# A change to a kernel

A Trainium2 kernel in raw Bass. Each change is traced through the code before it is run; then its result is given, and at the end why.

## The inputs

From the reference program:

~~~python
D_MODEL = 1024
BATCH = 1
SEQ = 256
DEPTH = 2
CTX_LEN = 256
GRID_W = 64
CONV_DIM = 512
CONV_K = 31
NA_HEADS = 8
HEAD_DIM = 64
NA_DIM = NA_HEADS * HEAD_DIM
NA_KH_MAX = 8
NA_KW = 16
ROPE_THETA = 10000.0
FFN_DIM = 2816
FFN_CONV_K = 3
N_BRANCH = 2
EPS = 1e-6
GLU_END = 2 * CONV_DIM
QKV_END = GLU_END + 3 * NA_DIM
IN_DIM = QKV_END + N_BRANCH * D_MODEL
N_META = 16
A_HEAD_DIM = 64
A_W = D_MODEL // 2
A_HEADS = A_W // A_HEAD_DIM
IDX_HEADS = 8
IDX_DIM = 64
TOPK_MAX = 256
B_HEAD_DIM = 64
B_HALF = B_HEAD_DIM // 2
B_W = D_MODEL // 4
B_HEADS = B_W // B_HEAD_DIM
C_HEAD_DIM = 64
C_W = D_MODEL // 4
C_HEADS = C_W // C_HEAD_DIM
RET_CHUNK = 128
ROPE_BASE = 10000.0
REL_BUCKETS = 32
REL_MAX_DIST = 128
D_FF = 4 * D_MODEL
Q_BLOCK = 128
IN_SIZES = (A_W, A_W, A_W, IDX_HEADS * IDX_DIM, IDX_DIM, IDX_HEADS, B_W, B_W, B_W, C_W, C_W, C_W, C_W)
IN_COLS = sum(IN_SIZES)
_first_inputs = second_inputs
_narrow_inputs = second_inputs
_drawn_inputs = setup_inputs
def setup_inputs(seed=0):
    out = dict(first_inputs(seed))
    for name, value in second_inputs(seed + 1).items():
        if name != "x":
            out[name + "_2"] = value
    return out
def setup_inputs(seed=0):
    import zlib
    import numpy as np
    out = dict(_drawn_inputs(seed))
    spreads = {}
    factors = {'na_rpb': 4.416, 'diff_lambda_2': 3.727}
    for name, (base, spread) in spreads.items():
        noise = np.random.default_rng([zlib.crc32(name.encode()), seed]).standard_normal(out[name].shape)
        drawn = base * np.exp(spread * noise) if base else spread * noise
        out[name] = jnp.asarray(drawn.astype(out[name].dtype))
    for name, factor in factors.items():
        out[name] = (out[name] * factor).astype(out[name].dtype)
    return out
~~~

## The kernel

This version passes the check below. Parts that the changes do not touch are left out, as marked.

~~~python
import math
from contextlib import ExitStack
import concourse.bass as bass
import numpy as np
from concourse import mybir
F32 = mybir.dt.float32
F32R = mybir.dt.float32r
ALU = mybir.AluOpType
ACT = mybir.ActivationFunctionType
AXX = mybir.AxisListType.X
P = 128
D = 1024
DC = D // P
SEQ = 256
CTX = 256
DEPTH = 2
# ... lines 17 to 19 left out
GRID_W = 64
# ... lines 21 to 24 left out
HD = 64
QC = HEADS * HD // P
FF_C = 2816 // P
RPB_PAD = 128
T_BOTH = SEQ + CTX
META = 16
T2 = SEQ + META
TOPK = 64
A_HEADS = 8
IDX_HEADS = 8
B_HEADS = 4
C_HEADS = 4
FF2_C = 4 * D // P
N1, N2, N0 = META + P, T2, META
S1, S2, S0 = 0, N1, N1 + N2
# ... lines 40 to 42 left out
RING = 4
# ... lines 44 to 53 left out
N_SLABS = DEPTH * (L1_SLABS + L2_SLABS)
# ... lines 55 to 66 left out
PRM2_N = _n
# ... lines 68 to 75 stand in the diff
TAB_N = _n
def lambda_init(layer):
    return 0.8 - 0.6 * math.exp(-0.3 * layer)
def build(nc, A, out, marks):
# ... lines 80 to 93 left out
    def done(name, key, by=1):
        s = sem(GROUP.get(name, name))
        counts[GROUP.get(name, name)] += by
        assert (name, key) not in seen, (name, key)
        seen[name, key] = counts[GROUP.get(name, name)]
        return s, by
    def again(name, n):
        counts[name] += n
    def after(name, key, plus=0):
        at_ = SAME.get(name, name)
        return sem(GROUP.get(at_, at_)), marks.get((name, key), 1) + plus
    with ctx:
        top = [16512]
        def at(name, shape, dt, offset):
            t = nc.alloc_sbuf_tensor_at(name, [P, *shape], dt, offset=offset)
            return t[(slice(None),) * (len(shape) + 1)]
        def sb(name, shape, dt=F32):
            n = int(np.prod(shape)) * 4
            t = at(name, shape, dt, top[0])
            top[0] += -(-n // 32) * 32
            assert top[0] <= nc.sbuf_usable_end, name
            return t
        bank = [ctx.enter_context(nc.psum_tensor(f"bank{i}", [P, 512], F32)) for i in range(8)]
        lin, aux = bank[0:4], bank[4:8]
# ... lines 118 to 124 stand in the diff
        cvec = sb("cvec", [DC, 2])
        cth = sb("cth", [DC, 2])
# ... lines 127 to 131 left out
        eps = sb("eps", [8])
        sq = sb("sq", [2, 512])
        nb_at = top[0]
        nb = sb("nb", [4, 512])
        nt, nr = nb[:, 0:2, :], nb[:, 2:4, :]
        work = top[0]
# ... lines 138 to 146 left out
        glu_t = at("glu_t", [2, 512], F32, work)
        dn_hi = at("dn_hi", [2, 512], F32R, nb_at)
# ... lines 149 to 156 stand in the diff
        h_at = top[0]
        h_hi = sb("h_hi", [DC, T_BOTH], F32R)
# ... lines 159 to 172 left out
        V = sb("V", [4, 512])
# ... lines 174 to 182 left out
        end1 = top[0]
        cos1, sin1, win = tab1[:, 0:SEQ], tab1[:, SEQ:2 * SEQ], tab1[:, 2 * SEQ:2 * SEQ + GRID_W]
        o = h_at
# ... lines 186 to 197 stand in the diff
        o = g_at
        pj = at("pj", [L2_FRONT, T2], F32, o)
        V2 = at("V2", [3, 1024], F32, o + L2_FRONT * T2 * 4)
# ... lines 201 to 204 left out
        o_lo = at("o_lo", [DC, T2], F32R, o + DC * T2 * 4)
# ... lines 206 to 215 stand in the diff
        bc_r = pj[:, QCR:QCR + 4, :]
        vec = at("vec", [VLEN], F32, cv_at)
# ... lines 218 to 227 stand in the diff
            a, b = PRM1[name]
# ... lines 229 to 233 left out
        first = {}
        n = 0
        for kind, size in (("l1", L1_SLABS), ("l2", L2_SLABS)):
# ... lines 237 to 240 left out
        def streams(ap, layer, lo=0, hi=SEQ):
# ... lines 242 to 261 left out
        def unit_steps(t, others):
            steps = []
# ... lines 264 to 271 left out
        L2_PLAN = [("slab", c) for c in range(KI, QCR)] + [("wi", 0)]
        for n, c in enumerate(range(QCR, QB)):
            L2_PLAN += [("slab", c), ("index", 2 * n), ("index", 2 * n + 1)]
        for q in range(4):
# ... lines 276 to 289 stand in the diff
            if st[0] in ("slab", "vals"):
# ... lines 291 to 296 stand in the diff
            return slice(META if layer and not key else 0, T2)
# ... lines 298 to 301 left out
        def l2_bank(step):
            at_ = L2_AT[step[0], step[1], 0] if step[0] == "vals" else L2_AT[step]
            return at_ % 4
# ... lines 305 to 313 left out
        def _(sp):
# ... lines 315 to 382 left out
            for layer in range(DEPTH):
# ... lines 384 to 393 left out
                if layer == 0:
                    up_slab = gate + 4 * DC
                    loads(up_slab + 1)
                    sp.wait_ge(*after("merged", (0, DC - 1)))
                    tb = A["tables"]
                    sp.dma_start(oneh[0:32, 0, :], tb[0:32, TAB["onehot"][0]:TAB["onehot"][1]]).then_inc(*done("vec_in", 0, 16))
                    sp.dma_start(oneh[0:12, 1, :], tb[0:12, TAB["vmask"][0]:TAB["vmask"][1]]).then_inc(*done("vec_in", 1, 16))
                    sp.dma_start(relb[0:32, :], A["rel_bias"]).then_inc(*done("vec_in", 2, 16))
# ... lines 402 to 404 left out
                else:
                    down_slab = first["l2", 0] - FF_C
                    loads(down_slab + 7)
# ... lines 408 to 429 stand in the diff
            for r in range(2):
# ... lines 431 to 433 left out
            for c in range(DC):
                sp.wait_ge(*after("out_ready", c))
                sp.dma_start(out[c * P:(c + 1) * P, :], nb[:, c % 4, 0:SEQ]).then_inc(*done(f"stored{c % 4}", c, 16))
            for c in range(DC - 4, DC):
                sp.wait_ge(*after(f"stored{c % 4}", c))
# ... lines 439 to 441 left out
        def _(pool):
            def rest(q, it=None):
                plus = 0 if it is None else it * 8
                pool.wait_ge(sem("w_hi_ready"), q + 1 + plus)
                s = q % RING
                for p in range(LO_PIECES):
# ... lines 448 to 459 stand in the diff
            def round_weights(q, it=None):
# ... lines 461 to 469 left out
                    nxt[0] += 1
# ... lines 471 to 477 stand in the diff
            act.dma_start(tab1[:, :], tb[:, TAB["cos1"][0]:TAB["win"][1]]).then_inc(*done("tab1_in", 0, 16))
            act.dma_start(prm2[:, :, :], A["prm2"]).then_inc(*done("const2_in", 0, 16))
            act.dma_start(fin_g[:, :, :], A["fin_g"]).then_inc(*done("const2_in", 1, 16))
            act.wait_ge(*after("const_in", 1))
            act.activation(cth[:, :, :], cvec[:, :, :], ACT.Tanh, scale=0.5).then_inc(*done("c_tanh", 0))
            def ada_copy(g):
                act.wait_ge(sem("ada_slab_read"), ADA_GROUP * ADA_UNIT * (g + 1))
# ... lines 485 to 492 stand in the diff
                        ahead(slab + c)
# ... lines 494 to 497 left out
                    dst = rinv[:, 0:T] if not summed and c == 0 else sq[:, c % 2, 0:T]
                    act.activation(dst, X_[:, c, 0:T], ACT.Square).then_inc(*done("norm_sq", (tag, c)))
# ... lines 500 to 709 left out
            def network2(layer):
# ... lines 711 to 715 left out
                ahead(s)
# ... lines 717 to 727 stand in the diff
                        ahead(s + L2_AT[step])
# ... lines 729 to 735 stand in the diff
                            copy(pj[:, c, cols], ps, scale=scale).then_inc(*done("p2_out", (layer, c)))
                    elif kind == "vals":
                        ahead(s + L2_AT[step])
                        if step[2] == 3:
                            for tt in range(3):
                                n = P if tt else META
# ... lines 742 to 747 stand in the diff
                            act.wait_ge(*after("index_sum", (layer, k - 2)))
                        act.activation(relu2[:, k % 2, :], aux[k % 2][:, 0:N1 + N2], ACT.Relu)\
                            .then_inc(*done("index_relu", (layer, k)))
                    elif kind == "S" and UNITS[k][0] != "c":
# ... lines 752 to 756 left out
                        for t, (lo, n) in enumerate(tiles2(layer)):
                            m = 3 * (k % 3) + t
                            act.activation(p2[:, k % 3, lo:lo + n], aux[k % 2][:, lo:lo + n], ACT.Exp,
                                           bias=small[:, m:m + 1], accum_out=small[:, 9 + m:10 + m])\
                                .then_inc(*done("exp2", (layer, k, t)))
                    elif kind == "T" and UNITS[k][0] != "c" and UNITS[k][0::2] != ("b", 0):
# ... lines 763 to 770 stand in the diff
                        r = slice((h % 2) * HD, (h % 2) * HD + HD)
                        if name == "a":
                            dst = o_hi[r, h // 2, cols2(layer)]
                        else:
                            dst = bc_raw[r, h // 2 + (2 if name == "c" else 0), cols2(layer)]
                        copy(dst, aux[3][r, cols2(layer)]).then_inc(*done("unit_out", (layer, k)))
                    elif kind == "bc_square":
                        act.wait_ge(*after("gate2", (layer, GC + 1)))
                        act.wait_ge(*after("unit_out", (layer, C_HEADS + 2 * B_HEADS - 1)))
# ... lines 780 to 788 stand in the diff
                    elif kind == "mix" and k == 0:
# ... lines 790 to 792 left out
                for c in range(DC):
# ... lines 794 to 799 left out
                    dst = ff_sum if c == 0 else sq[:, c % 2, 0:T2]
                    act.activation(dst, H[:, c, :], ACT.Square).then_inc(*done("norm_sq", (tag, c)))
# ... lines 802 to 846 left out
        def _(pe):
            readers = {}
            def claim(b):
                if b in readers:
                    pe.wait_ge(*after(*readers.pop(b)))
# ... lines 852 to 1181 left out
            def network2(layer):
# ... lines 1183 to 1189 left out
                for step in L2_PLAN:
                    kind, k = step[0:2]
                    if kind == "slab":
# ... lines 1193 to 1195 left out
                        else:
                            chunk(s + L2_AT[step], l2_bank(step), T2, u_hi, u_lo, (layer, "p2", k), reader,
                                  t0=cols2(layer, is_key(k)).start)
                        if QCR < k < QB:
                            rope2(layer, k - 1)
                    elif kind == "vals":
# ... lines 1202 to 1204 left out
                        for j in range(2):
                            kk = 2 * q + j
                            wh, wl = (w[:, i % RING, j * 512:(j + 1) * 512] for w in (w_hi, w_lo))
                            for tt in range(3):
# ... lines 1209 to 1211 left out
                                t0 = 0 if tt == 0 else META + (tt - 1) * P
                                a, al = (x[:, kk, t0:t0 + P] for x in (u_hi, u_lo))
# ... lines 1214 to 1219 left out
                        if q == 3:
                            for tt in range(3):
# ... lines 1222 to 1243 stand in the diff
                            .then_inc(*done("index_dot", (layer, k)))
                        readers[4 + k % 2] = ("index_relu", (layer, k))
# ... lines 1246 to 1248 left out
                        turn2(layer, k)
# ... lines 1250 to 1261 stand in the diff
                for m in range(RING - 1):
# ... lines 1263 to 1319 left out
            def mix2(layer, s, m, ks):
# ... lines 1321 to 1326 left out
                elif m == 0:
                    pe.wait_ge(*after("unit_lo", (layer, A_HEADS - 1)))
# ... lines 1329 to 1334 left out
            def scores2(layer, t):
                name, h, c = UNITS[t]
                r = slice((h % 2) * HD + 32 * c, (h % 2) * HD + 32 * c + (32 if name == "b" else HD))
                Q, K = {"a": (QA, KA), "b": (QB, KB), "c": (QCR, KCR)}[name]
                q, kk = pj[r, Q + h // 2, :], pj[r, K + h // 2, :]
# ... lines 1340 to 1352 stand in the diff
                o = aux[t % 2]
                pe.matmul(o[:, S1:S1 + N1], q[:, META:META + P], kk[:, 0:N1], start=True, stop=True)
                mm = pe.matmul(o[:, S2:S2 + N2], q[:, META + P:T2], kk[:, 0:N2], start=True, stop=True)
                if layer == 0:
                    mm = pe.matmul(o[:, S0:S0 + N0], q[:, 0:P], kk[:, 0:N0], start=True, stop=True)
                mm.then_inc(*done("score2", (layer, t)))
# ... lines 1359 to 1388 stand in the diff
            pe.wait_ge(*after("c_silu", 0))
            for layer in range(DEPTH):
# ... lines 1391 to 1395 left out
        def _(dve):
            def tt(o, a, b, op):
                return dve.tensor_tensor(o, a, b, op)
            def ts(o, a, s1, op0, s2=None, op1=None):
                if op1 is None:
                    return dve.tensor_scalar(o, a, s1, None, op0)
                return dve.tensor_scalar(o, a, s1, s2, op0, op1)
            def stt(o, a, s, b, op0, op1):
                return dve.scalar_tensor_tensor(out=o, in0=a, scalar=s, in1=b, op0=op0, op1=op1)
            def inverse(ap, root, name, key):
                dve.wait_ge(*after(root, key))
                dve.reciprocal(ap, ap).then_inc(*done(name, key))
                dve.wait_ge(*after(name, key))
# ... lines 1409 to 1416 left out
                def rest(c):
                    dve.wait_ge(*after("norm_hi", (tag, c)))
                    for st, cols in streams_:
                        h = hi[:, c, cols].bitcast(F32)
                        if shift is None:
                            i = tt(lo[:, c, cols], nb[:, c % 4, cols], h, ALU.subtract)
                        else:
                            i = stt(lo[:, c, cols], nb[:, c % 4, cols], shift(c, st), h, ALU.add, ALU.subtract)
                        i.then_inc(*(done("norm_lo", (tag, c)) if st == streams_[-1][0] else done("norm_lo_part", (tag, c))))
# ... lines 1426 to 1546 left out
                def rest(h):
                    r = slice((h % 2) * HD, (h % 2) * HD + HD)
                    dve.wait_ge(*after("attn_hi", (layer, h)))
                    tt(at_lo[r, h // 2, 0:T], aux[3][r, 0:T], at_hi[r, h // 2, 0:T].bitcast(F32), ALU.subtract)\
                        .then_inc(*done("attn_lo", (layer, h)))
# ... lines 1552 to 1720 left out
            def rope2(layer, c):
# ... lines 1722 to 1724 left out
                tt(aux[1][:, cols], aux[1][:, cols], sin2[:, cols], ALU.mult).then_inc(*done("rope2_part", (layer, c)))
# ... lines 1726 to 1732 left out
                tt(src, aux[1][:, cols], src, ALU.add).then_inc(*done("rope2_out", (layer, c)))
            def biased_max(layer, t):
# ... lines 1735 to 1737 left out
                if t == C_HEADS:
                    dve.wait_ge(*after("bias2_in", (layer, len(tiles2(layer)) - 1)))
# ... lines 1740 to 1750 stand in the diff
                        .then_inc(*done("max2", (layer, t, n_)))
            def probabilities(layer, t):
                name, h, comp = UNITS[t]
                if name == "c":
                    if layer == 0:
                        dve.wait_ge(*after("tab2_in", 1))
# ... lines 1757 to 1765 stand in the diff
                dve.wait_ge(*after("exp2", (layer, t, last)))
                dve.reciprocal(small[:, 18 + m:19 + m + last], small[:, 9 + m:10 + m + last]).then_inc(*done("recip2", (layer, t)))
                dve.wait_ge(*after("recip2", (layer, t)))
                if name == "b" and comp:
                    ts(small[:, 18 + m:19 + m + last], small[:, 18 + m:19 + m + last], lam[:, 5:6], ALU.mult).then_inc(*done("recip2b", (layer, t)))
                    dve.wait_ge(*after("recip2b", (layer, t)))
                for n_, (lo, n) in enumerate(tiles2(layer)):
                    pr = p2[:, t % 3, lo:lo + n]
# ... lines 1774 to 1780 left out
            def network2(layer):
# ... lines 1782 to 1801 left out
                tt(lam[:, 4:5], lam[:, 3:4], lam[:, 2:3], ALU.subtract).then_inc(*done("lam_part", (layer, 2)))
                dve.wait_ge(*after("lam_part", (layer, 2)))
                ts(lam[:, 5:6], lam[:, 4:5], lam_i, ALU.subtract).then_inc(*done("lam_part", (layer, 3)))
                a = PRM2["dnorm"][0]
# ... lines 1806 to 1813 stand in the diff
                    dve.wait_ge(*after("unit_out", (layer, t)))
                    tt(o_lo[r, h // 2, cols2(layer)], aux[3][r, cols2(layer)], o_hi[r, h // 2, cols2(layer)].bitcast(F32), ALU.subtract)\
                        .then_inc(*done("unit_lo", (layer, h)))
                for step in VECTOR_PLAN:
# ... lines 1818 to 1827 stand in the diff
                        for t, (lo, n) in enumerate(((S1, N1), (S2, N2))):
                            w = wis[:, 8 * t + h:8 * t + h + 1]
# ... lines 1830 to 1837 left out
                        if h == IDX_HEADS - 1:
                            dve.wait_ge(*after("index_sum", (layer, h)))
                            tt(score[:, :], score[:, :], causal, ALU.add).then_inc(*done("top", (layer, 0)))
                            dve.wait_ge(*after("top", (layer, 0)))
                    elif kind == "top":
# ... lines 1843 to 1850 left out
                        if r == TOPK // 8 - 1:
                            ts(nsel[:, :], score[:, :], TAKEN / 2, ALU.is_gt, NEG, ALU.mult).then_inc(*done("selected", layer))
                            dve.wait_ge(*after("selected", layer))
                    elif kind == "slab":
                        if QCR < k < QB:
                            rope2(layer, k - 1)
                        if k >= GC:
                            dve.wait_ge(*after("p2_out", (layer, k)))
# ... lines 1859 to 1865 left out
                    elif kind == "T":
# ... lines 1867 to 1878 stand in the diff
                        else:
                            i = stt(nr[:, c % 2, cols], nt[:, c % 2, cols], par2(layer, "rnorm", c - 2), pj[:, GC + c - 2, cols],
# ... lines 1881 to 1955 left out
def shape_tables():
    t = np.zeros((P, TAB_N), np.float32)
    def put(name, v):
        a, b = TAB[name]
        t[:v.shape[0], a:b] = v
# ... lines 1961 to 1971 left out
    sel = np.zeros((P, 8))
    for g in range(4):
# ... lines 1974 to 1979 stand in the diff
    ang = np.zeros((P, SEQ), f)
# ... lines 1981 to 1997 left out
    put("causal", c)
    lg = np.log1p(-np.exp2(-5.0 - np.arange(C_HEADS)))
# ... lines 2000 to 2008 stand in the diff
    bucket = np.where(n < 16, n, np.minimum(large, 31))
    put("onehot", (bucket[None, :] == np.arange(32)[:, None]) & (dist >= 0)[None, :])
# ... lines 2011 to 2015 left out
def weight_stream(w):
    slabs = []
    def tiles(m, c0):
        return m[:, c0:c0 + P].reshape(-1, P, P).transpose(1, 0, 2).reshape(P, -1)
# ... lines 2020 to 2038 left out
    for l in range(DEPTH):
        m = w["w_in_2"][l]
        at = {"qa": 0, "ka": 512, "va": 1024, "qi": 1536, "ki": 2048, "qb": 2120, "kb": 2376, "vb": 2632,
              "qc": 2888, "kc": 3144, "vc": 3400, "gc": 3656}
        def feature(names):
# ... lines 2044 to 2050 stand in the diff
        wide(m[:, at["va"]:at["va"] + 512])
# ... lines 2052 to 2061 left out
def kernel(**inputs):
# ... lines 2063 to 2078 left out
    arrays = {
# ... lines 2080 to 2086 left out
        "fin_g": np.stack([by_feature(w["final_norm_g"]), by_feature(w["final_norm_2"])], axis=1),
        "rpb": rpb,
# ... lines 2089 to 2095 stand in the diff
        nc = bacc.Bacc("TRN2", target_bir_lowering=False, num_devices=1)
# ... lines 2097 to 2105 left out
~~~

## The check

Each version is built for the chip and then run in the instruction-level simulator with its race detector on. The run must end, and the outputs must be finite and agree with the reference within bounds. A version can fail by a data race, a semaphore race, a deadlock, NaN or inf, wrong values, a read of memory that it has not written, or a refusal by the build. The simulator fills memory that was never written with NaN and refuses most reads of bytes that still belong to an earlier tile.

## Change 1, to the kernel above

~~~diff
--- before.py
+++ after.py
@@ -68,8 +68,8 @@
 TAB = {}
 _n = 0
 for _name, _w in (("ident", P), ("ones_d", P), ("ones_c", P), ("ones_h", P), ("perm1", P), ("perm2", P),
-                  ("sel", 8), ("cos1", SEQ), ("sin1", SEQ), ("win", GRID_W),
-                  ("cos2", T2), ("sin2", T2), ("causal", N1 + N2), ("decay1", 4 * 384), ("decay0", 4 * T2),
+                  ("sel", 8), ("hsel", 16), ("cos1", SEQ), ("sin1", SEQ), ("win", GRID_W),
+                  ("cos2", T2), ("sin2", T2), ("causal", N1 + N2), ("decay", 4 * 512),
                   ("onehot", VLEN), ("vmask", VLEN)):
     TAB[_name] = (_n, _n + _w)
     _n += _w
@@ -118,7 +118,7 @@
         raw = sb("raw", [RING, SLAB])
         w_hi = sb("w_hi", [RING, SLAB], F32R)
         w_lo = sb("w_lo", [RING, SLAB], F32R)
-        cst = sb("cst", [6 * P + 8])
+        cst = sb("cst", [6 * P + 24])
         prm = sb("prm", [DEPTH, PRM1_N])
         prm2 = sb("prm2", [DEPTH, PRM2_N])
         fin_g = sb("fin_g", [2, DC])
@@ -149,8 +149,7 @@
         dn_lo = at("dn_lo", [2, 512], F32R, nb_at + 4096)
         ada_part = at("ada_part", [2, 512], F32, work + 4096)
         p2 = at("p2", [3, S_ALL], F32, work)
-        pt0 = at("pt0", [2, T2], F32, work + 5184)
-        pt1 = at("pt1", [2, 384], F32, work + 7360)
+        pt = at("pt", [2, 512], F32, work + 5184)
         relu2 = at("relu2", [2, N1 + N2], F32, work + 5184)
         x_at = top[0]
         X = sb("X", [DC, T_BOTH])
@@ -186,12 +185,10 @@
         u_hi = at("u_hi", [DC, T2], F32R, o)
         u_lo = at("u_lo", [DC, T2], F32R, o + DC * T2 * 4)
         H = at("H", [DC, T2], F32, o + 2 * DC * T2 * 4)
-        decay0 = at("decay0", [4, T2], F32, o + 3 * DC * T2 * 4)
-        assert 3 * DC * T2 * 4 + 4 * T2 * 4 <= 2 * DC * T_BOTH * 4
-        tab2 = at("tab2", [2 * T2 + N1 + N2 + 4 * 384], F32, x_at)
+        tab2 = at("tab2", [2 * T2 + N1 + N2 + 4 * 512], F32, x_at)
         cos2, sin2, causal = tab2[:, 0:T2], tab2[:, T2:2 * T2], tab2[:, 2 * T2:2 * T2 + N1 + N2]
-        decay1 = tab2[:, 2 * T2 + N1 + N2:].rearrange("p (h n) -> p h n", h=4)
-        n_tab2 = 2 * T2 + N1 + N2 + 4 * 384
+        decay = tab2[:, 2 * T2 + N1 + N2:].rearrange("p (h n) -> p h n", h=4)
+        n_tab2 = 2 * T2 + N1 + N2 + 4 * 512
         score = at("score", [N1 + N2], F32, x_at + n_tab2 * 4)
         nsel = at("nsel", [N1 + N2], F32, x_at + (n_tab2 + N1 + N2) * 4)
         assert n_tab2 + 2 * (N1 + N2) <= DC * T_BOTH
@@ -206,10 +203,9 @@
         o += 2 * DC * T2 * 4
         bias2 = at("bias2", [A_HEADS + B_HEADS, S_ALL], F32, o)
         o += (A_HEADS + B_HEADS) * S_ALL * 4
-        wi_w = at("wi_w", [2, DC, 8], F32R, o)
-        wi_r = at("wi_r", [DC, 8], F32, o + 512)
-        lamp = at("lamp", [4 * 32], F32, o + 768)
-        assert o + 1280 <= end1, (o, end1)
+        wi_t = at("wi_t", [2 * P], F32, o)
+        lamp = at("lamp", [4 * 32], F32, o + 1024)
+        assert o + 1536 <= end1, (o, end1)
         assert g_at + 2 * FF2_C * T2 * 4 <= o
         KI, QI, QCR, KCR, QB, KB, QA, KA, GC = 0, 1, 5, 7, 9, 11, 13, 17, 21
         bc_raw = pj[:, QI:QI + 4, :]
@@ -218,10 +214,12 @@
         oneh = at("oneh", [2, VLEN], F32, cv_at + VLEN * 4)
         relb = at("relb", [A_HEADS + B_HEADS], F32, cv_at + 3 * VLEN * 4)
         ff_sum = nb[:, 3, 0:T2]
+        bc_inv = sq[0:8, 0, :]
         wis, lam = small[:, 32:48], small[:, 96:104]
         ident = cst[:, 0:P]
         ones_d, ones_c, ones_h = (cst[:, i * P:(i + 1) * P] for i in (1, 2, 3))
         perm1, perm2, sel = cst[:, 4 * P:5 * P], cst[:, 5 * P:6 * P], cst[:, 6 * P:6 * P + 8]
+        hsel = cst[:, 6 * P + 8:6 * P + 24]
         by_distance = nc.dram_tensor("bias_by_distance", (A_HEADS + B_HEADS, P, VLEN), F32).ap()
         by_offset = nc.dram_tensor("rpb_by_offset", (DEPTH, HEADS, 7, GRID_W, RPB_PAD), F32).ap()
         def par(layer, name, c=None, plus=0):
@@ -276,14 +274,19 @@
             L2_PLAN += [("vals", 1, q), ("top", 2 * q), ("top", 2 * q + 1)]
         L2_PLAN += [("slab", c) for c in range(QB, QA)]
         beside = [[("slab", c)] for c in range(QA, GC)] + [[("vals", 0, q)] for q in range(4)]
-        beside += [[("slab", GC)], [("slab", GC + 1)], []]
-        beside += [[("bc_square", 0)], [("bc_root", 0), ("bc_norm", 0)]]
+        beside += [[("slab", GC)], [("slab", GC + 1)]]
+        beside += [[("bc_square", 0)], [("bc_root", 0)], [("bc_spread", 0), ("bc_norm", 0)]]
         beside += [[("bc_rest", c), ("bc_norm", c + 1)] for c in range(3)]
         beside += [[("bc_rest", 3), ("mix", 0), ("mix", 1)], [("mix", 2)]]
-        VECTOR_PLAN = list(L2_PLAN)
+        VECTOR_PLAN, SCALAR_PLAN = list(L2_PLAN), list(L2_PLAN)
         for t in range(N_UNITS + 2):
             steps = unit_steps(t, beside[t])
             L2_PLAN += steps
+            mine = {k: [st for st in steps if st[0] == k] for k in "STV"}
+            if any(st[0] in ("slab", "vals") for st in beside[t]):
+                SCALAR_PLAN += mine["V"] + mine["S"] + beside[t] + mine["T"]
+            else:
+                SCALAR_PLAN += mine["V"] + beside[t] + mine["T"] + mine["S"]
             VECTOR_PLAN += [st for k in ("T", "S", "V") for st in steps if st[0] == k] + beside[t]
         L2_AT = {}
         for st in L2_PLAN:
@@ -291,6 +294,7 @@
                 L2_AT[st] = len(L2_AT)
         assert len(L2_AT) == L2_FRONT + 8
         TILES = ((S1, N1), (S2, N2), (S0, N0))
+        CHOICE_SLAB = 18
         def tiles2(layer):
             return TILES[0:2] if layer else TILES
         def cols2(layer, key=False):
@@ -408,22 +412,17 @@
                     sp.wait_ge(*after("up_kept", layer))
                     sp.wait_ge(*after("vec_out", 0))
                     sp.dma_start(H[:, :, 0:META], A["meta"]).then_inc(*done("meta_in", 0, 16))
-                    sp.dma_start(wi_r[:, :, :], A["wi"][0]).then_inc(*done("wi_in", 0, 16))
                     sp.dma_start(lamp[:, :], A["lam"][0:1, :].to_broadcast((P, P))).then_inc(*done("lam_in", 0, 16))
-                    sp.dma_start(decay0[0:16, :, :], tb[0:16, TAB["decay0"][0]:TAB["decay0"][1]]
-                                 .rearrange("p (h n) -> p h n", h=4)).then_inc(*done("tab2_in", 0, 16))
                     for r in range(3):
                         loads(down_slab + 9 + 2 * r)
                         load_bias2(0, r)
             front = first["l2", 0]
             loads(front + 7)
             sp.wait_ge(*after("fin1", DC - 1))
-            sp.dma_start(tab2[:, :], tb[:, TAB["cos2"][0]:TAB["decay1"][1]]).then_inc(*done("tab2_in", 1, 16))
+            sp.dma_start(tab2[:, :], tb[:, TAB["cos2"][0]:TAB["decay"][1]]).then_inc(*done("tab2_in", 1, 16))
             loads(front + L2_SLABS - FF2_C)
             sp.wait_ge(*after("lam_sum", (0, 1)))
             sp.dma_start(lamp[:, :], A["lam"][1:2, :].to_broadcast((P, P))).then_inc(*done("lam_in", 1, 16))
-            sp.wait_ge(*after("wi_lo", 0))
-            sp.dma_start(wi_r[:, :, :], A["wi"][1]).then_inc(*done("wi_in", 1, 16))
             front = first["l2", 1]
             loads(front + 8)
             sp.wait_ge(*after("chunk", (0, "ff2")))
@@ -448,12 +447,27 @@
                     part = slice(p * SLAB // LO_PIECES, (p + 1) * SLAB // LO_PIECES)
                     i = pool.tensor_tensor(w_lo[:, s, part], raw[:, s, part], w_hi[:, s, part].bitcast(F32), ALU.subtract)
                 i.then_inc(sem("w_lo_ready"), 1)
-            reps = N_SLABS // 8
-            with pool.Fori(0, reps) as it:
-                for b in range(8):
-                    rest(b, it)
-            for q in range(reps * 8, N_SLABS):
-                rest(q)
+            pos = [0]
+            def rests(upto):
+                reps = (upto - pos[0]) // 8
+                if reps > 1:
+                    with pool.Fori(0, reps) as it:
+                        for b in range(8):
+                            rest(pos[0] + b, it)
+                    pos[0] += reps * 8
+                while pos[0] < upto:
+                    rest(pos[0])
+                    pos[0] += 1
+            for layer in range(DEPTH):
+                rests(first["l2", layer] + CHOICE_SLAB)
+                pool.wait_ge(*after("selected", layer))
+                for r in range(2):
+                    pool.wait_ge(*after("bias2_in", (layer, r)))
+                for h in range(A_HEADS):
+                    b = bias2[:, h, 0:N1 + N2]
+                    pool.tensor_tensor(b, b, nsel[:, :], ALU.add).then_inc(*done("bias_chosen", (layer, h)))
+                    rests(first["l2", layer] + CHOICE_SLAB + h + 1)
+            rests(N_SLABS)
         @block.scalar
         def _(act):
             nxt = [0]
@@ -471,7 +485,7 @@
             def copy(dst, src, **kw):
                 return act.activation(dst, src, ACT.Copy, **kw)
             tb = A["tables"]
-            act.dma_start(cst[:, :], tb[:, TAB["ident"][0]:TAB["sel"][1]]).then_inc(*done("const_in", 0, 16))
+            act.dma_start(cst[:, :], tb[:, TAB["ident"][0]:TAB["hsel"][1]]).then_inc(*done("const_in", 0, 16))
             act.dma_start(cvec[:, :, :], A["cvec"]).then_inc(*done("const_in", 1, 16))
             act.dma_start(X[:, :, :], A["x_in"]).then_inc(*done("x_in", 0, 16))
             act.dma_start(prm[:, :, :], A["prm1"]).then_inc(*done("prm_in", 0, 16))
@@ -485,8 +499,8 @@
                 if g >= 2:
                     act.wait_ge(*after("ada_turned", g - 2))
                 copy(ada_part[:, g % 2, :], aux[2 + g % 2][:, :]).then_inc(*done("ada_part_out", g))
-            def root(dst, mean, name, key):
-                act.activation(dst, mean, ACT.Sqrt, bias=eps[:, 0:1]).then_inc(*done(name, key))
+            def root(dst, mean, name, key, m=P):
+                act.activation(dst, mean, ACT.Sqrt, bias=eps[0:m, 0:1]).then_inc(*done(name, key))
             def norm(tag, X_, T, k_ready, summed=True, slab=None):
                 for c in range(DC):
                     if slab is not None:
@@ -717,11 +731,9 @@
                 both = [(0, slice(0, T2))]
                 norm_round((layer, 3), u_hi, None, both)
                 ahead(s + 1)
-                act.wait_ge(*after("wi_in", layer))
-                copy(wi_w[:, 0, :, :], wi_r[:, :, :]).then_inc(*done("wi_hi", layer))
                 act.wait_ge(*after("lam_sum", (layer, 1)))
                 act.activation(lam[:, 2:4], lam[:, 0:2], ACT.Exp).then_inc(*done("lam_exp", layer))
-                for step in L2_PLAN:
+                for step in SCALAR_PLAN:
                     kind, k = step[0:2]
                     if kind == "slab":
                         c = k
@@ -729,7 +741,12 @@
                         act.wait_ge(*after("chunk", (layer, "p2", c)))
                         cols = cols2(layer, is_key(c))
                         ps = lin[l2_bank(step)][:, cols]
-                        if c >= GC:
+                        if c == KI:
+                            copy(wi_t[64:72, :], lin[l2_bank(step)][64:72, META:T2]).then_inc(*done("wi_out", layer))
+                            copy(pj[0:64, c, :], ps[0:64, :]).then_inc(*done("p2_out", (layer, c)))
+                            act.wait_ge(*after("p2_out", (layer, c)))
+                            act.dma_start(pj[64:128, c, :], pj[0:64, c, :]).then_inc(*done("ki_twice", layer, 16))
+                        elif c >= GC:
                             act.activation(nt[:, c % 2, cols], ps, ACT.Tanh, scale=0.5).then_inc(*done("p2_out", (layer, c)))
                         else:
                             scale = HD ** -0.5 if QA <= c < KA or KCR <= c < QB else 32 ** -0.5 if QB <= c < KB else 1.0
@@ -742,6 +759,10 @@
                                 act.wait_ge(*after("chunk", (layer, "v2", k, tt)))
                                 copy(V2[0:n, tt, k * 512:(k + 1) * 512], lin[(l2_bank(step) + tt) % 4][0:n, :])\
                                     .then_inc(*done("v2_out", (layer, k, tt)))
+                            act.wait_ge(*after("v2_out", (layer, k, 0)))
+                            for p0 in (32, 64)[0:2 - layer]:
+                                act.dma_start(V2[p0:p0 + META, 0, k * 512:(k + 1) * 512], V2[0:META, 0, k * 512:(k + 1) * 512])\
+                                    .then_inc(*done("v2_meta", (layer, k, p0), 16))
                     elif kind == "index":
                         act.wait_ge(*after("index_dot", (layer, k)))
                         if k >= 2:
@@ -763,8 +784,7 @@
                         if k >= 2 and has_values(k - 2):
                             act.wait_ge(*after("pv2", (layer, k - 2)))
                         act.wait_ge(*after("turned2", (layer, k)))
-                        copy(pt0[0:META, k % 2, cols2(layer)], aux[k % 2][0:META, cols2(layer)]).then_inc(*done("pt2", (layer, k, 0)))
-                        copy(pt1[:, k % 2, :], aux[2][:, 0:384]).then_inc(*done("pt2", (layer, k, 1)))
+                        copy(pt[:, k % 2, :], aux[2][:, :]).then_inc(*done("pt2", (layer, k)))
                     elif kind == "V" and has_values(k):
                         name, h, _ = UNITS[k]
                         act.wait_ge(*after("pv2", (layer, k)))
@@ -780,9 +800,8 @@
                         for c in range(4):
                             act.activation(nb[:, c, cols2(layer)], bc_raw[:, c, cols2(layer)], ACT.Square).then_inc(*done("bc_sq", (layer, c)))
                     elif kind == "bc_root":
-                        for c in range(4):
-                            act.wait_ge(*after("bc_summed", (layer, c)))
-                            root(bc_r[:, c, cols2(layer)], lin[c][:, cols2(layer)], "bc_root", (layer, c))
+                        act.wait_ge(*after("bc_summed", layer))
+                        root(bc_inv[:, cols2(layer)], lin[0][0:8, cols2(layer)], "bc_root", layer, 8)
                     elif kind == "bc_rest":
                         act.wait_ge(*after("bc_normed", (layer, k)))
                         copy(o_hi[:, 4 + k, cols2(layer)], nr[:, k % 2, cols2(layer)]).then_inc(*done("bc_hi", (layer, k)))
@@ -1222,22 +1241,19 @@
                                 seen["chunk", (layer, "v2", k, tt)] = seen["slab_used", i]
                                 readers[(l2_bank(step) + tt) % 4] = ("v2_out", (layer, k, tt))
                     elif kind == "wi":
-                        pe.wait_ge(*after("wi_lo", layer))
+                        pe.wait_ge(*after("wi_out", layer))
                         claim(6)
-                        for t in range(2):
-                            for kk in range(DC):
-                                t0 = META + t * P
-                                a, al = (x[:, kk, t0:t0 + P] for x in (u_hi, u_lo))
-                                o = aux[2][:, 8 * t:8 * t + 8]
-                                pe.matmul(o, a, wi_w[:, 0, kk, :], start=kk == 0, stop=False)
-                                pe.matmul(o, al, wi_w[:, 0, kk, :], start=False, stop=False)
-                                mm = pe.matmul(o, a, wi_w[:, 1, kk, :], start=False, stop=kk == DC - 1)
+                        for i in range(2):
+                            mm = pe.matmul(aux[2][:, 8 * i:8 * i + 8], wi_t[64:72, i * P:(i + 1) * P], ident[64:72, 64:72],
+                                           start=True, stop=True)
                         mm.then_inc(*done("wi_made", layer))
-                        readers[6] = ("wi_out", layer)
+                        readers[6] = ("wi_scaled", layer)
                     elif kind == "index":
                         r = slice((k % 2) * HD, (k % 2) * HD + HD)
                         claim(4 + k % 2)
                         pe.wait_ge(*after("p2_out", (layer, QI + 3)))
+                        if k == 1:
+                            pe.wait_ge(*after("ki_twice", layer))
                         q = pj[r, QI + k // 2, :]
                         pe.matmul(aux[k % 2][:, S1:S1 + N1], q[:, META:META + P], pj[r, KI, 0:N1], start=True, stop=True)
                         pe.matmul(aux[k % 2][:, S2:S2 + N2], q[:, META + P:T2], pj[r, KI, 0:N2], start=True, stop=True)\
@@ -1250,12 +1266,21 @@
                     elif kind == "V" and has_values(k):
                         values2(layer, k)
                     elif kind == "bc_root":
+                        claim(0)
                         for c in range(4):
                             pe.wait_ge(*after("bc_sq", (layer, c)))
+                            mm = pe.matmul(lin[0][0:8, cols2(layer)], hsel[:, 6 - 2 * c:14 - 2 * c], nb[:, c, cols2(layer)], start=c == 0, stop=c == 3)
+                        mm.then_inc(*done("bc_summed", layer))
+                        readers[0] = ("bc_root", layer)
+                    elif kind == "bc_spread":
+                        pe.wait_ge(*after("bc_rinv", layer))
+                        for c in range(4):
                             claim(c)
-                            pe.matmul(lin[c][:, cols2(layer)], ones_h, nb[:, c, cols2(layer)], start=True, stop=True)\
-                                .then_inc(*done("bc_summed", (layer, c)))
-                            readers[c] = ("bc_root", (layer, c))
+                            for r in range(2):
+                                mm = pe.matmul(lin[c][r * HD:(r + 1) * HD, cols2(layer)], ident[0:8, 2 * c + r:2 * c + r + 1].to_broadcast((8, HD)),
+                                               bc_inv[:, cols2(layer)], start=True, stop=True)
+                            mm.then_inc(*done("bc_spread", (layer, c)))
+                            readers[c] = ("bc_x", (layer, c))
                     elif kind == "mix":
                         mix2(layer, s + L2_FRONT + 8, k, MIX_EARLY)
                 s += L2_FRONT + 8
@@ -1340,13 +1365,15 @@
                 if name == "c":
                     pe.wait_ge(*after("rope2_out", (layer, QB - 1)))
                     claim(4 + t % 2)
-                    pe.matmul(aux[t % 2][0:META, cols2(layer)], kk[:, 0:META], q[:, cols2(layer)], start=True, stop=True)
-                    claim(6)
-                    pe.matmul(aux[2][:, 0:256], kk[:, META:META + P], q[:, META:T2], start=True, stop=True)
-                    pe.matmul(aux[2][:, 256:384], kk[:, META + P:T2], q[:, META + P:T2], start=True, stop=True)\
+                    o = aux[t % 2]
+                    pe.matmul(o[:, 0:2 * P], kk[:, META:META + P], q[:, META:T2], start=True, stop=True)
+                    pe.matmul(o[:, 2 * P:3 * P], kk[:, META + P:T2], q[:, META + P:T2], start=True, stop=True)
+                    if layer == 0:
+                        pe.matmul(o[64:64 + META, 3 * P:3 * P + META], kk[:, 0:META], q[:, 0:META], start=True, stop=True)
+                    pe.matmul(o[0:META, 3 * P:4 * P], kk[:, 0:META], q[:, META:META + P], start=True, stop=True)
+                    pe.matmul(o[32:32 + META, 3 * P:4 * P], kk[:, 0:META], q[:, META + P:T2], start=True, stop=True)\
                         .then_inc(*done("score2", (layer, t)))
-                    readers[4 + t % 2] = ("pt2c", (layer, t, 0))
-                    readers[6] = ("pt2c", (layer, t, 1))
+                    readers[4 + t % 2] = ("pt2c", (layer, t))
                     return
                 pe.wait_ge(*after("p2_out", (layer, K + (3 if name == "a" else 1))))
                 claim(4 + t % 2)
@@ -1359,30 +1386,38 @@
                 readers[4 + t % 2] = ("exp2", (layer, t, len(tiles2(layer)) - 1))
             def turn2(layer, t):
                 pe.wait_ge(*after("prob2", (layer, t)))
-                claim(4 + t % 2)
-                pr = p2[:, t % 3, :]
-                o0 = aux[t % 2][0:META, :]
-                if layer == 0:
-                    pe.matmul(o0[:, 0:META], pr[0:META, S0:S0 + META], ident[0:META, 0:META], start=True, stop=True)
-                pe.matmul(o0[:, META:META + P], pr[:, S1:S1 + META], ident, start=True, stop=True)
-                pe.matmul(o0[:, META + P:T2], pr[:, S2:S2 + META], ident, start=True, stop=True)
                 claim(6)
-                pe.transpose(aux[2][:, 0:P], pr[:, S1 + META:S1 + META + P], ident)
-                pe.transpose(aux[2][:, P:2 * P], pr[:, S2 + META:S2 + META + P], ident)
-                pe.transpose(aux[2][:, 2 * P:3 * P], pr[:, S2 + META + P:S2 + T2], ident)\
+                pr, o = p2[:, t % 3, :], aux[2]
+                pe.transpose(o[:, 0:P], pr[:, S1 + META:S1 + META + P], ident)
+                pe.transpose(o[:, P:2 * P], pr[:, S2 + META:S2 + META + P], ident)
+                pe.transpose(o[:, 2 * P:3 * P], pr[:, S2 + META + P:S2 + T2], ident)
+                if layer == 0:
+                    pe.matmul(o[64:64 + META, 3 * P:3 * P + META], pr[0:META, S0:S0 + META], ident[0:META, 0:META], start=True, stop=True)
+                pe.matmul(o[0:META, 3 * P:4 * P], pr[:, S1:S1 + META], ident, start=True, stop=True)
+                pe.matmul(o[32:32 + META, 3 * P:4 * P], pr[:, S2:S2 + META], ident, start=True, stop=True)\
                     .then_inc(*done("turned2", (layer, t)))
-                readers[4 + t % 2] = ("pt2", (layer, t, 0))
-                readers[6] = ("pt2", (layer, t, 1))
+                readers[6] = ("pt2", (layer, t))
             def values2(layer, t):
                 name, h, _ = UNITS[t]
                 r = slice((h % 2) * HD, (h % 2) * HD + HD)
                 col = {"a": 0, "b": 512, "c": 768}[name] + h * HD
                 claim(7)
-                pe.wait_ge(*after("pt2c" if name == "c" else "pt2", (layer, t, 1)))
+                pe.wait_ge(*after("pt2c" if name == "c" else "pt2", (layer, t)))
                 pe.wait_ge(*after("v2_out", (layer, 0 if name == "a" else 1, 2)))
-                pe.matmul(aux[3][r, cols2(layer)], V2[0:META, 0, col:col + HD], pt0[0:META, t % 2, cols2(layer)], start=True, stop=False)
-                pe.matmul(aux[3][r, META:T2], V2[:, 1, col:col + HD], pt1[:, t % 2, 0:256], start=False, stop=False)
-                pe.matmul(aux[3][r, META + P:T2], V2[:, 2, col:col + HD], pt1[:, t % 2, 256:384], start=False, stop=True)\
+                if t in (0, C_HEADS + 2 * B_HEADS):
+                    pe.wait_ge(*after("v2_meta", (layer, 0 if name == "a" else 1, 32 if layer else 64)))
+                o, pr = aux[3][r, :], pt[:, t % 2, :]
+                if layer == 0:
+                    pe.matmul(o[:, 0:META], V2[64:64 + META, 0, col:col + HD], pr[64:64 + META, 3 * P:3 * P + META], start=True, stop=True)\
+                        .then_inc(*done("pv2_part", (layer, t, 0)))
+                pe.matmul(o[:, META:T2], V2[:, 1, col:col + HD], pr[:, 0:2 * P], start=True, stop=False)
+                if layer == 0:
+                    pe.wait_ge(*after("pv2_part", (layer, t, 0)))
+                pe.matmul(o[:, META:META + P], V2[0:META, 0, col:col + HD], pr[0:META, 3 * P:4 * P], start=False, stop=False)\
+                    .then_inc(*done("pv2_part", (layer, t, 1)))
+                pe.matmul(o[:, META + P:T2], V2[:, 2, col:col + HD], pr[:, 2 * P:3 * P], start=False, stop=False)
+                pe.wait_ge(*after("pv2_part", (layer, t, 1)))
+                pe.matmul(o[:, META + P:T2], V2[32:32 + META, 0, col:col + HD], pr[32:32 + META, 3 * P:4 * P], start=False, stop=True)\
                     .then_inc(*done("pv2", (layer, t)))
                 readers[7] = ("unit_lo", (layer, h)) if name == "a" else ("unit_out", (layer, t))
             pe.wait_ge(*after("const_in", 1))
@@ -1740,11 +1775,10 @@
                 dve.wait_ge(*after("score2", (layer, t)))
                 n_all = sum(n for _, n in tiles2(layer))
                 s = aux[t % 2][:, 0:n_all]
+                if name == "a":
+                    dve.wait_ge(*after("bias_chosen", (layer, h)))
                 tt(s, s, bias2[:, h if name == "a" else A_HEADS + h, 0:n_all], ALU.add).then_inc(*done("biased2", (layer, t)))
                 dve.wait_ge(*after("biased2", (layer, t)))
-                if name == "a":
-                    tt(s[:, 0:N1 + N2], s[:, 0:N1 + N2], nsel[:, :], ALU.add).then_inc(*done("chosen2", (layer, t)))
-                    dve.wait_ge(*after("chosen2", (layer, t)))
                 for n_, (lo, n) in enumerate(tiles2(layer)):
                     m = 3 * (t % 3) + n_
                     dve.tensor_reduce(small[:, m:m + 1], aux[t % 2][:, lo:lo + n], AXX, ALU.max, negate=True)\
@@ -1757,9 +1791,7 @@
                     dve.wait_ge(*after("score2", (layer, t)))
                     if t >= 2:
                         dve.wait_ge(*after("pv2", (layer, t - 2)))
-                    tt(pt0[0:META, t % 2, cols2(layer)], aux[t % 2][0:META, cols2(layer)], decay0[0:META, h, cols2(layer)], ALU.mult)\
-                        .then_inc(*done("pt2c", (layer, t, 0)))
-                    tt(pt1[:, t % 2, :], aux[2][:, 0:384], decay1[:, h, :], ALU.mult).then_inc(*done("pt2c", (layer, t, 1)))
+                    tt(pt[:, t % 2, :], aux[t % 2][:, :], decay[:, h, :], ALU.mult).then_inc(*done("pt2c", (layer, t)))
                     return
                 m = 3 * (t % 3)
                 last = len(tiles2(layer)) - 1
@@ -1806,8 +1838,6 @@
                 ts(prm2[:, layer, a:a + 1], prm2[:, layer, a:a + 1], 1.0 - lam_i, ALU.mult).then_inc(*done("lam_part", (layer, 4)))
                 a = PRM2["rnorm"][0]
                 ts(prm2[:, layer, a:a + 2], prm2[:, layer, a:a + 2], 0.5, ALU.mult).then_inc(*done("lam_part", (layer, 5)))
-                dve.wait_ge(*after("wi_hi", layer))
-                tt(wi_w[:, 1, :, :], wi_r[:, :, :], wi_w[:, 0, :, :].bitcast(F32), ALU.subtract).then_inc(*done("wi_lo", layer))
                 def unit_rest(t):
                     h = UNITS[t][1]
                     r = slice((h % 2) * HD, (h % 2) * HD + HD)
@@ -1818,10 +1848,10 @@
                     kind, k = step[0:2]
                     if kind == "wi":
                         dve.wait_ge(*after("wi_made", layer))
-                        ts(wis, aux[2][:, 0:16], IDX_HEADS ** -0.5 * 64 ** -0.5, ALU.mult).then_inc(*done("wi_out", layer))
+                        ts(wis, aux[2][:, 0:16], IDX_HEADS ** -0.5 * 64 ** -0.5, ALU.mult).then_inc(*done("wi_scaled", layer))
                         if layer == 0:
                             dve.wait_ge(*after("tab2_in", 1))
-                        dve.wait_ge(*after("wi_out", layer))
+                        dve.wait_ge(*after("wi_scaled", layer))
                     elif kind == "index":
                         h = k
                         dve.wait_ge(*after("index_relu", (layer, h)))
@@ -1867,12 +1897,13 @@
                         probabilities(layer, k)
                     elif kind == "V" and UNITS[k][0] == "a":
                         unit_rest(k)
+                    elif kind == "bc_root":
+                        inverse(bc_inv[:, cols2(layer)], "bc_root", "bc_rinv", layer)
                     elif kind == "bc_norm":
                         c = k
-                        dve.wait_ge(*after("bc_root", (layer, 3)))
                         cols = cols2(layer)
-                        inverse(bc_r[:, c, cols], "bc_root", "bc_rinv", (layer, c))
-                        tt(nt[:, c % 2, cols], bc_raw[:, c, cols], bc_r[:, c, cols], ALU.mult).then_inc(*done("bc_x", (layer, c)))
+                        dve.wait_ge(*after("bc_spread", (layer, c)))
+                        tt(nt[:, c % 2, cols], bc_raw[:, c, cols], lin[c][:, cols], ALU.mult).then_inc(*done("bc_x", (layer, c)))
                         dve.wait_ge(*after("bc_x", (layer, c)))
                         if c < 2:
                             i = ts(nr[:, c % 2, cols], nt[:, c % 2, cols], par2(layer, "dnorm", 0), ALU.mult)
@@ -1974,6 +2005,9 @@
         for s in range(2):
             sel[32 * g + s, 2 * g + s] = 1
     put("sel", sel)
+    hsel = np.zeros((P, 16))
+    hsel[i, 6 + i // HD] = 1 / HD
+    put("hsel", hsel)
     f = np.float32
     pos = np.arange(SEQ)
     inv = (f(10000.0) ** (-np.arange(0, 32, 2, dtype=f) / f(32))).astype(f)
@@ -2000,9 +2034,14 @@
     def decay(keys, queries):
         d = queries[None, None, :] - keys[:, None, None]
         return np.where(d >= 0, np.exp(lg[None, :, None] * np.maximum(d, 0)), 0.0)
-    d1 = np.concatenate([decay(META + i, np.arange(META, T2)), decay(META + P + i, np.arange(META + P, T2))], axis=2)
-    put("decay1", d1.reshape(P, -1))
-    put("decay0", decay(np.arange(META), np.arange(T2)).reshape(META, -1))
+    q1, q2 = np.arange(META, META + P), np.arange(META + P, T2)
+    d = np.zeros((P, C_HEADS, 512))
+    d[:, :, 0:P], d[:, :, P:2 * P] = decay(META + i, q1), decay(META + i, q2)
+    d[:, :, 2 * P:3 * P] = decay(META + P + i, q2)
+    m = np.arange(META)
+    d[0:META, :, 3 * P:4 * P], d[32:32 + META, :, 3 * P:4 * P] = decay(m, q1), decay(m, q2)
+    d[64:64 + META, :, 3 * P:3 * P + META] = decay(m, m)
+    put("decay", d.reshape(P, -1))
     dist = T2 - 1 - np.arange(VLEN)
     n = np.maximum(dist, 0)
     large = 16 + (np.log(np.maximum(n, 1).astype(f) / f(16)) / f(math.log(8)) * f(16)).astype(np.int32)
@@ -2044,7 +2083,7 @@
             for name, n in names:
                 for c in range(n):
                     slabs.append(tiles(m, at[name] + c * P))
-        slabs.append(tiles(np.concatenate([m[:, 2048:2112]] * 2, axis=1), 0))
+        slabs.append(tiles(np.concatenate([m[:, 2048:2120], np.zeros_like(m[:, 0:56])], axis=1), 0))
         feature([("qi", 4), ("qc", 2), ("kc", 2)])
         wide(np.concatenate([m[:, at["vb"]:at["vb"] + 256], m[:, at["vc"]:at["vc"] + 256]], axis=1))
         feature([("qb", 2), ("kb", 2), ("qa", 4), ("ka", 4)])
@@ -2089,7 +2128,6 @@
         "meta": by_feature(w["meta_2"]).transpose(0, 2, 1),
         "rel_bias": w["rel_bias_2"],
         "lam": w["diff_lambda_2"].reshape(DEPTH, P),
-        "wi": w["w_in_2"][:, :, 2112:2120].reshape(DEPTH, DC, P, 8).transpose(0, 2, 1, 3),
     }
     arrays = {k: np.ascontiguousarray(v) for k, v in arrays.items()}
     def emit(marks):
~~~

### Trace

1. Hunks in order.
- Table list: `hsel` added; `decay1`/`decay0` become `decay`, 4*512 wide.
- `cst` gains 16 columns; `pt0`/`pt1` become `pt` [2,512]; `tab2` is resized and `decay0` goes.
- `wi_w`/`wi_r` become `wi_t`; `lamp` moves to o+1024; `bc_inv` is `sq[0:8,0]`.
- Plans: new `SCALAR_PLAN`, `bc_spread`, `CHOICE_SLAB = 18`.
- SP: loads of `wi` and `decay0` removed. Pool: `rests` plus eight adds of `nsel` into `bias2`.
- ACT: KI copied in two parts plus DMA `ki_twice`; `v2_meta` DMAs; one `pt2` copy; one `bc_root`.
- PE: `wi`, `index`, `bc_root`, `bc_spread`, `scores2`, `turn2`, `values2` (banks 0-3 and 4-7).
- DVE: `bias_chosen` wait, one `pt2c`, `wi_scaled`, `bc_norm` reading `lin[c]`. Host: tables, KI slab, `wi` array dropped.

2. Space. `S_ALL` is 144+272+16 = 432, so `p2` takes 3*432*4 = 5184 bytes. `pt` takes 4096 and ends at work+9280, below the old `pt1` end of 10432. `n_tab2` is 544+416+2048 = 3008; plus 832 makes 3840 <= 4096. `wi_t` takes 1024 bytes and `lamp` 512, so the assert of 1536 matches. Whoever last used o+1280..1536 stands in left-out lines; the DMA into `lamp` still follows the `up_kept` wait.

3. Does `beside` cover `N_UNITS + 2` = 22 trips? 8+4+2+3+3+2 = 22. The removed `[]` pays for the new `bc_spread` entry.

4. Weights `wi`. Slab columns 2048:2120 give 72 outputs, padded by 56 zeros. ACT copies PSUM rows 64:72, columns 16:272 (256), into `wi_t`. PE waits `wi_out`, then multiplies `wi_t[64:72, 128]` by `ident[64:72,64:72]`: K=8 on one row start, M=128, N=8, a transpose into columns 0:8 and 8:16. DVE reads both under `wi_made`; claim(6) then follows `wi_scaled`. The KI bank is released by `p2_out`, incremented by the second copy on the same FIFO ACT queue, behind the `wi_out` copy.

5. Second half of KI. ACT waits for its own `p2_out` before the DMA reads `pj[0:64]`. Index 0 reads rows 0:64 only; index 1 is the first reader of 64:128 and waits `ki_twice`, 16 in layer 0 and 32 in layer 1.

6. `V2` copies. Both rows 32:48 and 64:80 are DMA targets in layer 0, only 32:48 in layer 1. Counts: layer 0 k=1 gives 16, 32; k=0 gives 48, 64; layer 1 gives 80, 96. Could the wait for 32 at t=0 be met by the k=0 copies? These are issued after chunks of beside[11], which PE makes after `values2(0)`. The waited value is each time the total issued, so all data has landed. PE waits 64 again at t=12 before any `a` unit.

7. Accumulation in `values2`, layer 0. Columns 0:16 are written with start=True from rows 64:80. Then start=True over 16:272 clears bits, not data, and sets its own. The later parts use start=False on columns whose bits are set, so they add. Row tiles 64, 0 and 32 write one bank, a forbidden overlap according to the Trainium skill's PSUM page. The wait on `pv2_part` 0 separates 64 from 0, and `pv2_part` 1 separates 0 from 32; the K=128 matmuls between use every row group. The next unit's claim(7) covers the unit boundary.

8. Transposed layout. `turn2` writes partitions 0:16, 32:48 and 64:80 of columns 384:512, starts at multiples of 32, M=16. `values2` reads exactly those rows of `pt`. The full copy `aux[2][:, :]` also carries rows nobody wrote this time; is that memory never written? The earlier copy `aux[2 + g % 2][:, :]` reads the whole of that bank in the passing version. For `c` units `aux[0]`/`aux[1]` are read to column 512; their earlier full-width writers are in left-out network 1 lines, where T is 512. The surplus results are never used.

9. Decay table. Columns 0:256 hold keys META+i against queries 16:272, 256:384 the second key block against the second queries, 384:512 the META keys at rows 0, 32, 64. This equals the matmul layout in `scores2`.

10. RMS of b/c heads. `hsel[:, 6-2c:14-2c]` puts the two ones at columns 2c and 2c+1, c=3 starting at 0. Four matmuls accumulate into `lin[0][0:8]`, start at c=0 only. ACT takes the root, DVE inverts it at t=15, PE spreads row 2c+r over 64 partitions at t=16. DVE then has one PSUM input. `nb` is overwritten by `nt` only after `bc_root`, itself after `bc_summed`.

11. Pool. Does blocking on `selected` starve `w_lo`? Slabs 0-4, 5-8, 9-12 (`vals` 1) precede the last `top`; 18 is needed only at t=1. For bias h Pool needs slabs to 17+h; h=7 needs slab 24, processed at t=7, while its reader is unit 19. Loop waits are `pos+b+1+8*it`, the slot unchanged as 8 is a multiple of RING.

12. Pool waits `bias2_in` (layer,0) and (layer,1), while layer 0 issues three loads. If one semaphore counts them and they overlap, 32 could be met without the second load; the Trainium skill's DMA page warns of shared counts. `load_bias2` is left out, so whether it waits for the previous load is not visible. DVE's wait on the last index is safe either way. This stays an open risk.

13. Later writes of `bias2` and `nsel` in layer 1: DVE waited on `bias_chosen`, and PE and SP follow through `ff2`, so Pool's reads are ordered before them.

14. `SCALAR_PLAN`, trip t=5: V(3), S(5), slab, T(4). S(5) needs `max2(5)`; DVE runs T(4), S(5), and T(4) needs `exp2(4)` from the previous trip. PE's `scores2(5)` claims a bank freed by unit 3. ACT's V(3) waits for `pv2(3)`, fed by `pt2c(3)` from the previous DVE trip. At t=15 `bc_root` waits for PE alone, which needs `exp2(13)`, already issued. The `p2` slot of exp(t) belonged to t-3, whose T was done at t-2; where t-3 is a `b` unit of component 0, the T of t-2, done at t-1, reads it last. No cycle appears.

15. Weighing: layout, counts and plans agree. The riskiest access is the Pool's read of `bias2` under an intermediate count. The riskiest visible access, row tiles in bank 7, is closed by the waits on `pv2_part` (layer, t, 0) and (layer, t, 1). The forecast is a pass, with a semaphore race as the main alternative.

Verdict before the run: it passes the check (chance of passing: 62 in 100).

### Result

The version passed the check. It also gave the right result on a Trainium2 chip.

## Why change 1 passed

A near version failed with a data race:

~~~text
PsumBankConflict: PSUM bank conflict (core 0): PE WRITE(bank7) and the earlier PE WRITE(bank7) both use PSUM bank 7, partitions 0-31, and nothing orders them: the earlier instruction is PE instruction #6785 and engine PE is only synchronized with PE instructions through #6784. PSUM collision: two Tensor Engine matmuls from different row tiles (stationary operands at SBUF partitions 64 and 0, tiling mode 32x64) write the same PSUM bank quadrant (partitions 0-63 and 0-63) without ordering. The PE array runs different row tiles of one tiling mode concurrently; on trn2 this is NRT error 1004 (PSUM_COLLISION) at 4 or more fp32 columns per matmul and silently wrong sums at 1-2 columns.
[cut]
~~~

From that version to this one:

~~~diff
--- before.py
+++ after.py
@@ -1409,8 +1409,13 @@
                 o, pr = aux[3][r, :], pt[:, t % 2, :]
                 if layer == 0:
-                    pe.matmul(o[:, 0:META], V2[64:64 + META, 0, col:col + HD], pr[64:64 + META, 3 * P:3 * P + META], start=True, stop=True)
+                    pe.matmul(o[:, 0:META], V2[64:64 + META, 0, col:col + HD], pr[64:64 + META, 3 * P:3 * P + META], start=True, stop=True)\
+                        .then_inc(*done("pv2_part", (layer, t, 0)))
                 pe.matmul(o[:, META:T2], V2[:, 1, col:col + HD], pr[:, 0:2 * P], start=True, stop=False)
-                pe.matmul(o[:, META:META + P], V2[0:META, 0, col:col + HD], pr[0:META, 3 * P:4 * P], start=False, stop=False)
+                if layer == 0:
+                    pe.wait_ge(*after("pv2_part", (layer, t, 0)))
+                pe.matmul(o[:, META:META + P], V2[0:META, 0, col:col + HD], pr[0:META, 3 * P:4 * P], start=False, stop=False)\
+                    .then_inc(*done("pv2_part", (layer, t, 1)))
                 pe.matmul(o[:, META + P:T2], V2[:, 2, col:col + HD], pr[:, 2 * P:3 * P], start=False, stop=False)
+                pe.wait_ge(*after("pv2_part", (layer, t, 1)))
                 pe.matmul(o[:, META + P:T2], V2[32:32 + META, 0, col:col + HD], pr[32:32 + META, 3 * P:4 * P], start=False, stop=True)\
                     .then_inc(*done("pv2", (layer, t)))
~~~

The riskiest place is `values2`, where one PSUM bank (bank 7, `aux[3]`) takes matmuls whose stationary operands start at SBUF partitions 64, 0 and 32. The rule comes from the message and from the Trainium skill's PSUM page: different row tiles of one tiling mode may not write one bank quadrant at once, and program order on the Tensor Engine does not prevent it.

The near version issued the `V2[64:64 + META, ...]` matmul and later the `V2[0:META, ...]` matmul with no wait. Its message names exactly "SBUF partitions 64 and 0, tiling mode 32x64" in bank 7. The K=128 matmul printed between them did not count as ordering there.

Here the first matmul increments `pv2_part` (layer, t, 0), and `pe.wait_ge(*after("pv2_part", (layer, t, 0)))` stands before the row-0 matmul. That one increments `pv2_part` (layer, t, 1), awaited before the `V2[32:32 + META, ...]` matmul. This second wait guards the pair 0 and 32 likewise; no run shows that pair failing alone. In layer 1 the row-64 matmul is absent, so only the second wait is needed. Across units, `claim(7)` waits for `unit_lo` or `unit_out`, which follow `pv2`.

The trace in hindsight. The forecast was right. Step 7 decided it: it names the row tiles 64, 0 and 32 in one bank and both `pv2_part` waits.

Step 7 also says "the K=128 matmuls between use every row group"; the fact is true, but the message shows that it did not count as ordering there, and the waits carry the argument.

Step 13 is not shown to be false: the waits on `bias_chosen` and on `chunk` (0, "ff2") are printed, but the body of the later loads stands in left-out lines. Step 10 misnames the two nonzero columns of `hsel` as ones; their entries are `1 / HD`, which makes the sum a mean, and the columns are as the step says.

Steps 2, 8 and 12 rested on left-out lines (`o+1280..1536`, the full-width writers, `load_bias2`). The pass settles those doubts for the simulator, and the chip run gave the right result once; it does not prove the shared count in step 12 safe on every schedule.

To carry over. When small-K matmuls of one tiling mode whose stationary operands start at different partitions (64, 0, 32) are made to write one PSUM bank quadrant, check for a semaphore wait or an explicit drain between each such pair; a full-height matmul between them did not count as ordering here.
